# A change to a kernel

A Trainium2 kernel in raw Bass. Each change is traced through the code before it is run; then its result is given, and at the end why.

## The inputs

From the reference program:

~~~python
D_MODEL = 1024
BATCH = 1
SEQ = 512
DEPTH = 1
CHUNK = 64
Q_BLOCK = 128
SB_HEADS = 8
SB_HEAD_DIM = 64
DA_HEADS = 4
DA_HEAD_DIM = 64
SB_WIDTH = SB_HEADS * SB_HEAD_DIM
DA_WIDTH = DA_HEADS * 2 * DA_HEAD_DIM
IN_WIDTH = 3 * SB_WIDTH + 3 * DA_WIDTH
N_BRANCH = 2
ROPE_THETA = 500000.0
ROPE_DIM = DA_HEAD_DIM // 4
D_FF = ((8 * D_MODEL // 3 + 255) // 256) * 256
EPS = 1e-6
NEG_INF = -1e30
DEPTH_2 = 2
N_A_LAYERS = DEPTH_2 // 2
N_B_LAYERS = DEPTH_2 - N_A_LAYERS
CONV_WIDTH = 31
FOX_HEADS = 16
FOX_HEAD_DIM = D_MODEL // FOX_HEADS
MEM_LEN = 256
MEM_HEADS = 4
MEM_HEAD_DIM = D_MODEL // MEM_HEADS
D_FF_2 = 4 * D_MODEL
RMS_EPS = 1e-6
LN_EPS = 1e-5
_drawn_inputs = setup_inputs
def setup_inputs(seed=0):
    out = dict(first_inputs(seed))
    for name, value in second_inputs(seed + 1).items():
        if name != "x":
            out[name + "_2"] = value
    return out
def setup_inputs(seed=0):
    import zlib
    import numpy as np
    out = dict(_drawn_inputs(seed))
    spreads = {}
    factors = {'g_mix': 2.729,
     'g_q': 4.988,
     'g_k': 6.311,
     'lam_q1': 8.0,
     'lam_k2': 3.271,
     'g_sub': 5.567,
     'b_gate': 8.0,
     'g_ffn': 4.05,
     'norm_mix_g_2': 4.217,
     'norm_mem_g_2': 8.0,
     'norm_memsrc_g_2': 8.0,
     'conv_pw1_b_2': 8.0,
     'conv_dw_b_2': 5.806,
     'conv_ln_g_2': 3.746,
     'conv_ln_b_2': 8.0,
     'conv_pw2_b_2': 3.119,
     'kv_norm_g_2': 7.291,
     'norm_ff_g_2': 3.988}
    for name, (base, spread) in spreads.items():
        noise = np.random.default_rng([zlib.crc32(name.encode()), seed]).standard_normal(out[name].shape)
        drawn = base * np.exp(spread * noise) if base else spread * noise
        out[name] = __import__('jax').numpy.asarray(drawn.astype(out[name].dtype))
    for name, factor in factors.items():
        out[name] = (out[name] * factor).astype(out[name].dtype)
    return out
~~~

## The kernel

This version passes the check below. Parts that the changes do not touch are left out, as marked.

~~~python
from contextlib import ExitStack
import numpy as np
import concourse.bass as bass
from concourse import mybir
P = 128
T = 512
D = 1024
KD = D // P
QB = T // P
MEM = 256
MB = MEM // P
FF1 = 2816
FF1_TILES = FF1 // P
# ... lines 14 to 16 left out
FOX_PAIRS = D // P
# ... lines 18 to 26 stand in the diff
EPS = 1e-6
# ... lines 28 to 41 left out
COL = {}
_n = 0
for _name, _rows in VECTORS:
    COL[_name] = _n
# ... lines 46 to 50 left out
VEC_COLS = 4 * P
# ... lines 52 to 62 left out
    before = (row < col).astype(np.float32)
# ... lines 64 to 68 left out
    for base in (0, 64):
        for half in (0, 8):
            cos[base + half:base + half + 8] = np.cos(ang)
            sin[base + half:base + half + 8] = np.sin(ang) if half else -np.sin(ang)
    first = np.concatenate([later, before, half_mean, cos, sin], 1)
# ... lines 74 to 92 left out
    def count(self, n, each=1):
        if self.turn is None:
            return n * each
        return self.turn * (self.per * each) + n * each
    def loop(self, eng, turns, per):
        assert per % 2 == 0
        return _Loop(self, eng, turns, per)
# ... lines 100 to 129 left out
def pick(x, i):
    if isinstance(i, int):
        return x[:, i]
    v = x[:, bass.ds(i, 1)]
    if len(v.shape) == 2:
        return v
    names = "abc"[:len(v.shape) - 2]
# ... lines 137 to 142 stand in the diff
        def at(name, kb, shape, dt=F32):
            return nc.alloc_sbuf_tensor_at("m_" + name, shape, dt, offset=BASE + int(kb * 1024))
        X = at("x", 0, [P, KD, T])
        HH = at("h_hi", 16, [P, KD, T], F32R)
        HL = at("h_lo", 32, [P, KD, T], F32R)
        RAW = at("raw", 48, [P, 2, KD, P])
        WH = at("w_hi", 56, [P, 2, KD, P], F32R)
        WL = at("w_lo", 64, [P, 2, KD, P], F32R)
# ... lines 151 to 156 left out
        FH = at("f_hi", 80, [P, 8, T], F32R)
# ... lines 158 to 165 stand in the diff
        MROWS = at("mem_rows", 186, [P, MB, D])
        CA = at("conv_a", 186, [P, T])
# ... lines 168 to 186 left out
        KT = [at(f"mem_k{i}", 144 + 16 * i, [P, KD, MEM]) for i in range(2)]
# ... lines 188 to 196 stand in the diff
        COS = at("cos", 146, [P, T])
# ... lines 198 to 207 left out
        QN, KN, VN, Q, K, V, ON = staging("a", 150)
        QR, KR = at("da_q_turned", 178, [P, T]), at("da_k_turned", 182, [P, T])
# ... lines 210 to 215 left out
        RS = at("rs", 180, [P, T])
# ... lines 217 to 241 left out
        ST = at("stats", 199, [P, 64])
# ... lines 243 to 259 left out
        VEC = at("vec", 202.75, [P, VEC_COLS])
# ... lines 261 to 267 left out
        SBK = BANKS[2:6]
# ... lines 269 to 285 left out
                return self.made[name]
# ... lines 287 to 293 stand in the diff
              "conv_pw1_w_2", "conv_pw2_w_2", "fox_wq_2", "fox_wo_2"]}
# ... lines 295 to 297 left out
        def _(sp):
            U = Units()
            def load(*halves):
                n = U.take()
                if n >= 2:
                    sp.wait_ge(s.w_lo, U.count(n - 1))
# ... lines 304 to 306 left out
            def unit(w, col, k0=0, nk=KD, width=P):
                h = nk - 4
                c = slice(col, col + width) if isinstance(col, int) else bass.ds(col, width)
                load((0, w[:, k0:k0 + 4, c]), (4, w[:, k0 + 4:k0 + 4 + h, c]))
# ... lines 311 to 323 left out
            def da_turned(n, t):
                x, turned, done = ((QN, QR, s.da_qr), (KN, KR, s.da_kr))[t]
# ... lines 326 to 360 left out
            def square(w, k0=0, nk=KD):
                with U.loop(sp, 4, 2) as i:
# ... lines 363 to 408 stand in the diff
            def memory_and_mlp(layer):
                square(W["mem_wq_2"][layer])
# ... lines 411 to 433 left out
        def _(pool):
            finals = [KD]
# ... lines 436 to 521 left out
        def _(act):
# ... lines 523 to 530 left out
                def f():
                    v = U.n + 2 + j
                    act.wait_ge(raw_in[v % 2], 32 * (v // 2 + 1))
                    act.wait_ge(s.unit_done, U.n)
                    act.activation(home[0][:, v % 2], RAW[:, v % 2], ACT.Copy).then_inc(s.w_hi, 1)
# ... lines 536 to 558 left out
            def gained(m, gains):
                act.wait_ge(s.x_final, finals[0] + m + 1)
                for g, hi, _ in gains:
                    act.activation(pick(hi, m), pick(X, m), ACT.Identity, scale=span(VEC[:], m + g, 1))\
                        .then_inc(s.xg_hi, 1)
# ... lines 564 to 611 left out
                def f():
                    act.wait_ge(sem_in, n + 1)
                    act.activation(dst[:].rearrange("p a b -> p (a b)"), src[:], ACT.Copy).then_inc(sem_out, 1)
# ... lines 615 to 646 left out
                    def f():
                        for g in range(3):
                            act.wait_ge(s.sb_spm, p * 8 + (4 * e + g + 2))
                            act.activation(sb_part(SPH[e], g), SP[e][g][:], ACT.Copy).then_inc(s.sb_sh, 1)
# ... lines 651 to 684 left out
                def f():
                    w = (b + 1) * P
                    act.wait_ge(s.da_tr, n * 4 + (b + 1))
                    act.activation(PT[:, b % 2, 0:w], TR[:, 0:w], ACT.Copy).then_inc(s.da_pt, 1)
# ... lines 689 to 716 left out
            first = da_pieces(0, None)
# ... lines 718 to 723 left out
            with U.loop(act, 4, 2) as i:
                for j in range(2):
# ... lines 726 to 731 left out
                    def merged(bank, free):
                        act.wait_ge(s.mg_f, m + 1)
                        act.activation(pick(MGH, m), pick(GATES, m), ACT.Copy).then_inc(s.mg_hi, 1)
                    step(merged, [act.drain, sigmoids])
            def idle(units):
                with U.loop(act, units // 2, 2):
                    step(None)
                    step(None)
# ... lines 740 to 782 stand in the diff
                    act.wait_ge(s.cv_u, m + 1)
                for j in range(first, last):
                    if j >= 4:
                        act.wait_ge(s.cv_added, m * (SUM_TAPS - 1) + max(j - 4, 1))
                    elif not at_start:
                        act.wait_ge(s.cv_added, (m - 1) * (SUM_TAPS - 1) + SUM_TAPS - 4 + j)
                    k = TAPS - beside - n + j
# ... lines 790 to 817 stand in the diff
                    act.activation(DIAG[:, j, :], IDENT, ACT.Identity, scale=VEC[:, c:c + 1])\
# ... lines 819 to 830 stand in the diff
                    act.wait_ge(s.ln_sq_used, k - 1)
                act.activation((LG, CA)[k % 2][:], CV[:, k, :], ACT.Square).then_inc(s.ln_sq, 1)
            norm(eps=EPSL, src=OB)
            for k in range(KD):
# ... lines 835 to 837 left out
                act.activation((LY, CG)[k % 2][:], H32[:, k % 2, :], ACT.Silu,
# ... lines 839 to 846 stand in the diff
                def ex(b):
                    act.wait_ge(s.me_nm, y + b + 1)
                    act.activation(MP[:, b % 2, :], SBK[b % 2][:, 0:MEM], ACT.Exp, scale=1.0 / 16,
                                   bias=ST[:, b:b + 1], accum_out=ST[:, 8 + b:9 + b]).then_inc(s.me_exp, 1)
                def pt(b):
                    act.wait_ge(s.me_tr, y + b + 1)
                    act.activation(MPT[:, b % 2, :], TR[:, 0:MEM], ACT.Copy).then_inc(s.me_pt, 1)
                def oh():
                    act.wait_ge(s.me_av, y + QB)
                    for t, bank in enumerate((OB, SBK[2])):
                        act.activation(OH[:, 2 * n + t, :], bank[:], ACT.Copy).then_inc(s.me_oh, 1)
# ... lines 858 to 872 left out
            def mlp(gains):
                for g in range(FF2_GROUPS):
                    with U.loop(act, 4, 2) as i:
                        for j in range(2):
                            n = relus[0]
                            def hidden(bank, free):
                                act.wait_ge(s.rl_full, i * 2 + (n + j + 1))
                                act.activation(pick(FH, i * 2 + j), F[:, j, :], ACT.Copy).then_inc(s.rl_hi, 1)
# ... lines 881 to 892 left out
            def left_rows():
                act.wait_ge(s.y_turned, 4)
                for b in range(QB):
                    act.activation(YR[:, b, 0:T], SBK[b][:], ACT.Copy).then_inc(s.y_copied, 1)
            for layer in range(2):
# ... lines 898 to 904 left out
                mlp([(COL["kv_norm_g_2"], HKH, HKL), (COL["norm_mix_g_2"] + KD, HH, HL)])
# ... lines 906 to 918 stand in the diff
                def fox_high(p):
                    def oh():
                        act.wait_ge(s.fx_av, p * 2 + 2)
                        act.activation(pick(FOH, p), OB[:], ACT.Copy).then_inc(s.fx_oh, 1)
                    return [] if p is None else [oh]
                def fox_split(p):
                    def f():
# ... lines 926 to 928 left out
                        act.activation(FQH[:], FQN[:], ACT.Copy).then_inc(s.fx_hi, 1)
                        act.activation(FKH[:], FKN[:], ACT.Copy).then_inc(s.fx_hi, 1)
                    return f
                def fox_pieces(p, prev, more=True):
                    def ex(x):
                        def f():
                            w = (x // 2 + 1) * P
                            act.wait_ge(s.fx_nm, p * 8 + (x + 1))
                            act.activation(FP[:, x % 2, 0:w], SBK[x % 4][:, 0:w], ACT.Exp, scale=-1.0,
                                           bias=ST[:, x:x + 1], accum_out=ST[:, 8 + x:9 + x]).then_inc(s.fx_exp, 1)
                        return f
                    def pt(g):
                        def f():
                            n = sum(x // 2 + 1 for x in FOX_TURNS[g])
                            act.wait_ge(s.fx_tr, p * 6 + (g + 1))
                            act.activation(fox_pt(FOX_TURNS[g][0], 0, n), TR[:, 0:n * P], ACT.Copy).then_inc(s.fx_pt, 1)
# ... lines 945 to 966 left out
        def _(dve):
# ... lines 968 to 974 left out
                def f():
                    v = U.n + 2 + j
                    dve.wait_ge(s.w_hi, v + 1)
                    dve.tensor_tensor(home[1][:, v % 2], RAW[:, v % 2], home[0][:, v % 2].bitcast(F32), ALU.subtract)\
                        .then_inc(s.w_lo, 1)
# ... lines 980 to 1071 left out
                def f():
                    for i, (full, hi, lo) in enumerate(((QN, QH, QL), (KN, KH, KL))):
                        dve.wait_ge(s.sb_hi, p * 2 + (i + 3))
                        dve.tensor_tensor(lo[p % 2][:], full[:], hi[p % 2][:].bitcast(F32), ALU.subtract)\
                            .then_inc(s.sb_cur, 1)
# ... lines 1077 to 1087 left out
                    def f():
                        for g in range(3):
                            dve.wait_ge(s.sb_sh, p * 6 + (3 * e + g + 1))
                            dve.tensor_tensor(SPL[e][g][:], SP[e][g][:], sb_part(SPH[e], g).bitcast(F32),
                                              ALU.subtract).then_inc(s.sb_sl, 1)
# ... lines 1093 to 1133 left out
                    def f():
                        dve.wait_ge(s.da_rs, n * 2 + (t + 1))
                        dve.tensor_tensor((Q, K)[t][:], (QN, KN)[t][:], RSD[t][:], ALU.mult).then_inc(s.da_cur, 1)
                        dve.drain()
# ... lines 1138 to 1229 left out
            def to_stream(final=True, bias=None, gains=(), pieces=None, ahead=False, third=None):
                base = highs[0]
# ... lines 1232 to 1245 left out
                with U.loop(dve, 2 if ahead else 4, 2) as i:
                    for j in range(2):
                        m = i * 2 + (4 + j if ahead else j)
                        step(residual(m, final, bias, gains, base), pieces(m) if pieces else ())
                        gained(m, gains, base)
# ... lines 1251 to 1276 stand in the diff
                return VEC[:, c:c + 1]
            def taps(m, first, last):
                done = DVE_TAPS * m
                for j in range(first, last):
# ... lines 1281 to 1283 left out
                    if j >= 2:
                        dve.wait_ge(s.cv_tap, done + j - 1)
# ... lines 1286 to 1292 left out
            def tile_done(m, n):
                x = CV[:, m, :]
                dve.wait_ge(s.cv_tap, DVE_TAPS * m + n)
                dve.wait_ge(s.cv_added, m * (SUM_TAPS - 1) + (SUM_TAPS if m < KD - 1 else SUM_TAPS_LAST) - 1)
# ... lines 1297 to 1299 left out
                if m == KD - 1:
                    dve.drain()
                    dve.wait_ge(s.cv_pe, 1)
                    last = dve.tensor_tensor(x, GB[0][:], x, ALU.add)
# ... lines 1304 to 1310 stand in the diff
                    dve.scalar_tensor_tensor(out=up, in0=CA[:], scalar=span(VEC[:], m + COL["conv_pw1_b_2"], 1),
                                             in1=CG[:], op0=ALU.add, op1=ALU.mult).then_inc(s.cv_u, 1)
                    dve.drain()
                def chunk(j):
                    def f():
                        if prev is None:
                            return
                        taps(prev, cut[j], cut[j + 1])
# ... lines 1319 to 1330 stand in the diff
                conv_steps(m, m - 1)
            taps(KD - 1, 0, TAPS - PE_TAPS_LAST - SUM_TAPS_LAST)
            tile_done(KD - 1, TAPS - PE_TAPS_LAST - SUM_TAPS_LAST)
            dve.wait_ge(s.ln_mean, 1)
            for k in range(KD):
                dve.tensor_tensor(CV[:, k, :], CV[:, k, :], TR[:], ALU.subtract).then_inc(s.ln_c, 1)
# ... lines 1337 to 1427 left out
            for layer in range(2):
# ... lines 1429 to 1434 left out
                normed()
# ... lines 1436 to 1458 stand in the diff
                    dve.drain()
                    dve.tensor_tensor(rest, OB[:], high.bitcast(F32), ALU.subtract)
                    dve.tensor_scalar(high_rows, high.bitcast(F32), part[0], None, ALU.mult)
# ... lines 1462 to 1468 stand in the diff
                            dve.wait_ge(s.fx_hi, p * 2 + (i + 1))
                            dve.tensor_tensor(lo[:], full[:], hi[:].bitcast(F32), ALU.subtract).then_inc(s.fx_cur, 1)
# ... lines 1471 to 1520 left out
        def _(pe):
# ... lines 1522 to 1570 left out
                def f():
                    pe.wait_ge(s.x_right_in, 16 * (QB + 2))
                    if k >= 6:
                        pe.wait_ge(s.x_final, k - 5)
                    x_columns(k)
# ... lines 1576 to 1594 left out
                def f():
                    pe.wait_ge(sem_in, need)
                    for b in range(QB):
                        last = turn(dst[:, b * P:(b + 1) * P], src[:, b * P:(b + 1) * P])
                    last.then_inc(sem_out, 1)
                return f
            def turned_o(src, sem_in, need, sem_out, dst=TR):
                def f():
                    pe.wait_ge(sem_in, need)
                    for b in range(QB):
                        last = turn(dst[:, b * P:(b + 1) * P], src[:, b, :])
                    last.then_inc(sem_out, 1)
# ... lines 1607 to 1827 left out
            done = 0
            for tiles1 in (8, 8, 6):
# ... lines 1830 to 1844 left out
                elif done == 8:
                    pe.wait_ge(s.mem_sumsq, 1)
# ... lines 1847 to 1868 stand in the diff
                first, last = isinstance(m, int) and m == 0, isinstance(m, int) and m == KD - 1
                return pe.matmul(TR[:], MEAN, pick(CV, m), start=first, stop=last)
            def last_taps():
                pe.wait_ge(s.cv_u, KD)
                pe.wait_ge(s.cv_diag, PE_TAPS_LAST)
                for j in range(PE_TAPS_LAST):
# ... lines 1875 to 1916 stand in the diff
                    def f():
# ... lines 1918 to 1973 left out
            for layer in range(2):
                memory_attention(layer)
                mlp()
                if layer == 1:
# ... lines 1978 to 1995 stand in the diff
                            pe.wait_ge(s.fx_out, p)
# ... lines 1997 to 2043 left out
                            7.5: [tr(3)], 8.5: [tr(4)], 9.5: [tr(5)], 10.5: [av(1)]}
# ... lines 2045 to 2051 stand in the diff
                hooks = {h * 0.75: fs for h, fs in fox_hooks(FOX_PAIRS - 1, FOX_PAIRS - 2).items()}
                square_behind(FOH, FOL, s.fx_out, 0, hooks, 7, FOX_HOME, SBK[0],
# ... lines 2054 to 2064 left out
            assert U.n == TOTAL, (U.n, TOTAL)
# ... lines 2066 to 2072 stand in the diff
    kept = {name: a for name, a in inputs.items() if name not in PACKED}
# ... lines 2074 to 2081 left out
~~~

## The check

Each version is built for the chip and then run in the instruction-level simulator with its race detector on. The run must end, and the outputs must be finite and agree with the reference within bounds. A version can fail by a data race, a semaphore race, a deadlock, NaN or inf, wrong values, a read of memory that it has not written, or a refusal by the build. The simulator fills memory that was never written with NaN and refuses most reads of bytes that still belong to an earlier tile.

## Change 1, to the kernel above

~~~diff
--- before.py
+++ after.py
@@ -18,9 +18,15 @@
 FOX_HEADS = 16
 MEM_HEADS = 4
 TAPS = 31
-SUM_TAPS = 12
+SUM_TAPS = 13
 SUM_TAPS_LAST = 8
 PAD = TAPS - 1
+MEM_UNITS = 32
+MEM_LAYER = MEM_UNITS // 2
+MEM_SPLIT_FIRST = 4
+MEM_TILES = ((0, 4),) + tuple((3 * m + 1, 3 * m + 4) for m in range(1, KD))
+MEM_TAIL = MEM_TILES[-1][1]
+MEM_TURN = 5
 PE_TAPS_LAST = 9
 FIRST_LOADS = 13
 LOWEST = -3e38
@@ -137,6 +143,12 @@
     return v.rearrange(f"p o {' '.join(names)} -> p (o {names[0]}) {' '.join(names[1:])}")
 def span(x, start, size):
     return x[:, start:start + size] if isinstance(start, int) else x[:, bass.ds(start, size)]
+def mem_unit(i):
+    layer, n = divmod(i, MEM_LAYER)
+    return layer, n // 2, n % 2 == 0
+def mem_evac(i):
+    layer, n = divmod(i, MEM_LAYER)
+    return (2 * layer + n // 8) * 6 + (n % 8 // 2 if n % 2 == 0 else 4)
 def build(nc, A, out, stop=None):
     with ExitStack() as ctx:
         BASE = (nc.sbuf_base + 63) // 64 * 64
@@ -158,8 +170,14 @@
         FL = at("f_lo", 96, [P, 8, T], F32R)
         SG = at("f_gate", 112, [P, 2, T])
         F = at("f_full", 116, [P, 2, T])
-        MN = [at("mn0", 112, [P, KD, MEM]), at("mn1", 72, [P, KD, MEM])]
-        MW = [at(f"mem_w{i}", kb, [P, KD, P]) for i, kb in enumerate((128, 132, 136, 140, 106, 190))]
+        MNH = at("mn_hi", 72, [P, KD, MEM], F32R)
+        MNL = at("mn_lo", 112, [P, KD, MEM], F32R)
+        MW = [at(f"mem_w{i}", kb, [P, D]) for i, kb in enumerate((128, 136, 104, 207, 190))]
+        MWH = [at(f"mem_w_high{i}", kb, [P, D], F32R) for i, kb in enumerate((128, 136, 104, 207, 190))]
+        MWL = [at(f"mem_w_low{i}", kb, [P, D], F32R) for i, kb in enumerate((132, 140, 108, 211, 215))]
+        SW = [at(f"mem_raw{i}", 144 + 4 * i, [P, D]) for i in range(3)]
+        SWL = [at(f"mem_raw_lo{i}", 144 + 4 * i, [P, D], F32R) for i in range(3)]
+        SWH = [at(f"mem_raw_hi{i}", 156 + 4 * i, [P, D], F32R) for i in range(2)]
         CV = at("conv", 80, [P, KD, T])
         UP = at("padded", 96, [P, PAD + T])
         DIAG = at("tap_diagonals", 99, [P, PE_TAPS_LAST, P])
@@ -188,9 +206,9 @@
         MV = [at(f"mem_v{i}", 152 + 16 * i, [P, MB, D]) for i in range(2)]
         MGH = at("merged_hi", 144, [P, KD, T], F32R)
         MGL = at("merged_lo", 160, [P, KD, T], F32R)
-        MX = at("mem_cols", 144, [P, KD, MEM])
-        ACCM = at("mem_sumsq", 152, [P, MEM])
-        RSM = at("mem_rs", 153, [P, MEM])
+        MX = at("mem_cols", 168, [P, KD, MEM])
+        ACCM = at("mem_sumsq", 166, [P, MEM])
+        RSM = at("mem_rs", 167, [P, MEM])
         LATER = at("later", 144, [P, P])
         BEFORE = at("before", 144.5, [P, P])
         HALF_MEAN = at("half_mean", 145, [P, P])
@@ -287,7 +305,9 @@
         s = Sems()
         raw_in = [s.raw_in0, s.raw_in1]
         bank_free = [s.bank_free0, s.bank_free1]
-        mw_in = [s.mw_in0, s.mw_in1, s.mw_in2, s.mw_in3, s.mw_in4, s.mw_in5]
+        mw_in = [s.mw_in0, s.mw_in1, s.mw_in2, s.mw_in3, s.mw_in4]
+        sw_io = [s.sw_io0, s.sw_io1, s.sw_io2]
+        mem_low = nc.dram_tensor("mem_low", (MEM_UNITS, P, D), F32, kind="Internal").ap()
         W = {n: A[n].rearrange("l (k p) n -> l p k n", p=P) for n in
              ["w_in", "w_branch_a", "w_branch_b", "w_gate", "w_out", "w_ffn_gate", "w_ffn_up",
               "w_ffn_down", "mem_wq_2", "mem_wk_2", "mem_wv_2", "mem_wo_2", "ff_w1_2", "ff_w2_2",
@@ -363,46 +383,75 @@
                     for j in range(2):
                         unit(w, i * (2 * P) + j * P, k0, nk)
             square(W["w_out"][0])
-            def mem_load(slot, name, layer, m):
-                c = slice(m * P, (m + 1) * P) if isinstance(m, int) else bass.ds(m * P, P)
-                for k0 in (0, 4):
-                    sp.dma_start(MW[slot][:, k0:k0 + 4, :], W[name][layer][:, k0:k0 + 4, c]).then_inc(mw_in[slot], 16)
-            MEM_KINDS = (("mem_wk_2", 0), ("mem_wv_2", 0), ("mem_wk_2", 1))
+            def mem_source(i):
+                layer, q, key = mem_unit(i)
+                if key:
+                    return W["mem_wk_2"][layer][:, :, q * P:(q + 1) * P]
+                return W["mem_wv_2"][layer][:, 2 * (q % 4):2 * (q % 4) + 2, q // 4 * T:(q // 4 + 1) * T]
+            def mem_raw(i, dst, done):
+                w = mem_source(i)
+                sp.dma_start(dst[:].rearrange("p (a b) -> p a b", a=w.shape[1]), w).then_inc(done, 16)
+            def split_in(i):
+                if i >= 3:
+                    sp.wait_ge(sw_io[i % 3], 32 * (i // 3))
+                mem_raw(i, SW[i % 3], sw_io[i % 3])
+            def split_out(i):
+                sp.wait_ge(s.sw_lo, i + 1)
+                sp.dma_start(mem_low[i], SWL[i % 3][:].bitcast(F32)).then_inc(sw_io[i % 3], 16)
+            ffn = U.n
+            split_at = {}
+            for i in range(MEM_UNITS):
+                split_at.setdefault(ffn + MEM_SPLIT_FIRST + 2 * i + 1, []).append(lambda i=i: split_in(i))
+                split_at.setdefault(ffn + MEM_SPLIT_FIRST + 2 * i + 6, []).append(lambda i=i: split_out(i))
+            def splits():
+                for f in split_at.pop(U.n, ()):
+                    if U.n == ffn + MEM_SPLIT_FIRST + 1:
+                        sp.wait_ge(s.unit_done, ffn)
+                    f()
+            def mem_load(i):
+                if i >= len(MW):
+                    sp.wait_ge(s.mem_done, i - len(MW) + 1)
+                mem_raw(i, MW[i % len(MW)], mw_in[i % len(MW)])
+                sp.dma_start(MWL[i % len(MW)][:].bitcast(F32), mem_low[i]).then_inc(mw_in[i % len(MW)], 16)
+            def ffn_unit(name, m, k0=0, nk=KD):
+                splits()
+                unit(W[name][0], m * P, k0, nk)
             for g0, tiles in ((0, 8), (8, 8), (16, 6)):
-                with U.loop(sp, tiles // 2, 4) as i:
-                    for j in range(2):
-                        unit(W["w_ffn_gate"][0], i * (2 * P) + (g0 + j) * P)
-                        unit(W["w_ffn_up"][0], i * (2 * P) + (g0 + j) * P)
+                for m in range(g0, g0 + tiles):
+                    ffn_unit("w_ffn_gate", m)
+                    ffn_unit("w_ffn_up", m)
                 if g0 == 16:
-                    for slot, (name, layer) in enumerate(MEM_KINDS):
-                        mem_load(slot, name, layer, 0)
-                    mem_load(3, "mem_wv_2", 1, 0)
-                square(W["w_ffn_down"][0], g0, tiles)
+                    for i in range(2):
+                        mem_load(i)
+                for m in range(KD):
+                    ffn_unit("w_ffn_down", m, g0, tiles)
             def conv_loads(m):
-                unit(W["conv_pw1_w_2"][0], m * P)
-                unit(W["conv_pw1_w_2"][0], m * P + D)
-                if isinstance(m, int) and m == 0:
-                    sp.wait_ge(s.unit_done, U.n - 2)
-                    mem_load(4, "mem_wv_2", 1, 1)
-                    mem_load(5, "mem_wv_2", 1, 2)
-                    return
-                for slot, (name, layer) in enumerate(MEM_KINDS):
-                    sp.wait_ge(s.mem_done, slot + 1 if isinstance(m, int) else m * 3 + (slot + 1))
-                    mem_load(slot, name, layer, m)
+                for half in (0, D):
+                    splits()
+                    unit(W["conv_pw1_w_2"][0], m * P + half)
             conv_loads(0)
+            sp.wait_ge(s.unit_done, U.n - 2)
+            mem_load(2)
             conv_loads(1)
-            with U.loop(sp, KD - 2, 2) as i:
-                conv_loads(i + 2)
+            while split_at:
+                for f in split_at.pop(min(split_at)):
+                    f()
+            for i in range(3):
+                sp.wait_ge(sw_io[i], 32 * ((MEM_UNITS - 1 - i) // 3 + 1))
+            mem_load(3)
+            mem_load(4)
+            for m in range(2, KD):
+                for i in range(*MEM_TILES[m - 2]):
+                    if i + len(MW) < MEM_UNITS:
+                        mem_load(i + len(MW))
+                conv_loads(m)
             for j in range(2):
+                for i in range(*MEM_TILES[KD - 2 + j]):
+                    if i + len(MW) < MEM_UNITS:
+                        mem_load(i + len(MW))
                 unit(W["conv_pw2_w_2"][0], j * P)
-            sp.wait_ge(s.mem_done, 6)
-            mem_load(3, "mem_wv_2", 1, 3)
-            mem_load(4, "mem_wv_2", 1, 6)
-            mem_load(5, "mem_wv_2", 1, 7)
-            sp.wait_ge(s.mem_done, 25)
-            mem_load(0, "mem_wv_2", 1, 4)
-            sp.wait_ge(s.mem_done, 26)
-            mem_load(1, "mem_wv_2", 1, 5)
+            for i in range(MEM_TAIL + len(MW), MEM_UNITS):
+                mem_load(i)
             with U.loop(sp, 3, 2) as i:
                 for j in range(2):
                     unit(W["conv_pw2_w_2"][0], i * (2 * P) + (2 + j) * P)
@@ -740,43 +789,65 @@
             last_sums([(COL["g_ffn"], HH, HL)])
             norm()
             done = 0
+            ffn = U.n
+            def split_high():
+                i, odd = divmod(U.n - 1 - ffn - MEM_SPLIT_FIRST, 2)
+                if odd or not 0 <= i < MEM_UNITS:
+                    return
+                act.wait_ge(sw_io[i % 3], 32 * (i // 3) + 16)
+                if i >= 2:
+                    act.wait_ge(s.sw_lo, i - 1)
+                act.activation(SWH[i % 2][:], SW[i % 3][:], ACT.Copy).then_inc(s.sw_hi, 1)
+            def memory_high(k, layer):
+                c = COL["norm_memsrc_g_2"] + KD * layer + k
+                act.activation(MNH[:, k, :], MX[:, k, :], ACT.Identity, scale=VEC[:, c:c + 1]).then_inc(s.mn, 1)
             for tiles1 in (8, 8, 6):
-                with U.loop(act, tiles1 // 2, 4) as i:
-                    for j in range(2):
-                        def silu(bank, free):
-                            act.wait_ge(s.ff_scaled, i * 2 + (done + j + 1))
-                            act.activation(SG[:, j, :], SG[:, j, :], ACT.Silu).then_inc(s.ff_gate, 1)
-                        def hidden(bank, free):
-                            act.wait_ge(s.ff_full, i * 2 + (done + j + 1))
-                            act.activation(pick(FH, i * 2 + j), F[:, j, :], ACT.Copy).then_inc(s.ff_hi, 1)
-                        step(silu)
-                        step(hidden)
+                for i in range(tiles1):
+                    j = i % 2
+                    def silu(bank, free):
+                        act.wait_ge(s.ff_scaled, done + i + 1)
+                        act.activation(SG[:, j, :], SG[:, j, :], ACT.Silu).then_inc(s.ff_gate, 1)
+                    def hidden(bank, free):
+                        act.wait_ge(s.ff_full, done + i + 1)
+                        act.activation(FH[:, i, :], F[:, j, :], ACT.Copy).then_inc(s.ff_hi, 1)
+                    step(silu)
+                    split_high()
+                    step(hidden)
+                    split_high()
                 done += tiles1
                 if done == tiles1:
                     for k in range(KD // 2):
                         act.wait_ge(s.mem_turned, k + 1)
                         act.activation(MX[:, 2 * k:2 * k + 2, :].rearrange("p a b -> p (a b)"), SBK[k][:], ACT.Copy)\
                             .then_inc(s.mem_cols, 1)
-                    idle(8)
                 elif done < FF1_TILES:
                     norm(dst=RSM)
-                    idle(8)
-            def memory_high(m):
-                def f():
-                    for layer in range(2):
-                        act.activation(pick(MN[layer], m), pick(MX, m), ACT.Identity,
-                                       scale=span(VEC[:], m + COL["norm_memsrc_g_2"] + KD * layer, 1)).then_inc(s.mn, 1)
-                return [f]
-            act.wait_ge(s.ff_lo, FF1_TILES)
-            act.wait_ge(s.mem_normed, KD)
-            last_sums([(COL["norm_mix_g_2"], HH, HL)], memory_high)
-            def mem_key(layer, m, q, bank):
-                act.wait_ge(s.mem_done, q + 1)
-                act.activation(pick(KT[layer], m), bank[:, 0:MEM], ACT.Copy).then_inc(s.mem_out, 1)
-            def mem_value(layer, m, q, bank):
-                act.wait_ge(s.mem_done, q + 1)
-                o = MV[layer][:, :, m * P:(m + 1) * P] if isinstance(m, int) else MV[layer][:, :, bass.ds(m * P, P)]
-                act.activation(o, bank[:, 0:MEM].rearrange("p (a b) -> p a b", b=P), ACT.Copy).then_inc(s.mem_out, 1)
+                else:
+                    act.wait_ge(s.ff_lo, FF1_TILES)
+                    act.wait_ge(s.mem_normed, KD)
+                gains = [(COL["norm_mix_g_2"], HH, HL)]
+                for m in range(KD):
+                    if done < FF1_TILES:
+                        step(None)
+                    else:
+                        step(lambda bank, free: gained(m, gains), [lambda: memory_high(m, 0)])
+                    split_high()
+            finals[0] += KD
+            def mem_high(i):
+                w = i % len(MW)
+                act.wait_ge(mw_in[w], 32 * (i // len(MW) + 1))
+                act.activation(MWH[w][:], MW[w][:], ACT.Copy).then_inc(s.sw_hi, 1)
+            def mem_out(i):
+                layer, q, key = mem_unit(i)
+                if key:
+                    act.wait_ge(s.mem_done, i + 1)
+                    c = q % 2 * MEM
+                    act.activation(KT[layer][:, q, :], SBK[3][:, c:c + MEM], ACT.Copy).then_inc(s.mem_out, 1)
+                elif q % 4 == 3:
+                    act.wait_ge(s.mem_done, i + 1)
+                    for b in range(MB):
+                        act.activation(MV[layer][:, b, q // 4 * T:(q // 4 + 1) * T], SBK[1 + b][:], ACT.Copy)\
+                            .then_inc(s.mem_out, 1)
             def products(m, first, last, n=SUM_TAPS, beside=0):
                 at_start = isinstance(m, int) and m == 0
                 if first == 0:
@@ -790,28 +861,25 @@
                     act.activation(PROD[j % 4][:], UP[:, k:k + T], ACT.Identity,
                                    scale=span(VEC[:], m + (TAP_COL + KD * k), 1)).then_inc(s.cv_prod, 1)
             def conv_steps(m):
-                first = isinstance(m, int) and m == 0
-                q = 0 if first else m * 3 + 3
-                if first:
+                if m == 0:
                     norm()
                 else:
                     products(m - 1, 0, SUM_TAPS // 2)
+                    for i in range(*MEM_TILES[m - 1]):
+                        mem_out(i)
+                if m == MEM_TURN:
+                    act.wait_ge(s.mem_done, MEM_LAYER)
+                    for k in range(KD):
+                        memory_high(k, 1)
                 step(None)
-                if not first:
+                for i in range(*MEM_TILES[m]):
+                    mem_high(i)
+                if m > 0:
                     products(m - 1, SUM_TAPS // 2, SUM_TAPS)
                 step(None)
-                if not first:
-                    mem_key(0, m, q, SBK[1])
                 act.wait_ge(s.cv_g, m + 1)
                 act.activation(CG[:], CG[:], ACT.Sigmoid, bias=span(VEC[:], m + (COL["conv_pw1_b_2"] + KD), 1))\
                     .then_inc(s.cv_sig, 1)
-                if first:
-                    mem_key(0, m, q, SBK[1])
-                mem_value(0, m, q + 1, SBK[2])
-                mem_key(1, m, q + 2, SBK[3])
-                if first:
-                    for j in range(3):
-                        mem_value(1, j, 3 + j, SBK[1 + j])
             def last_diagonals():
                 for j in range(PE_TAPS_LAST):
                     c = TAP_COL + KD * (TAPS - PE_TAPS_LAST + j) + KD - 1
@@ -819,12 +887,15 @@
                         .then_inc(s.cv_diag, 1)
             conv_steps(0)
             last_diagonals()
-            conv_steps(1)
-            with U.loop(act, KD - 2, 2) as i:
-                conv_steps(i + 2)
+            for m in range(1, KD):
+                conv_steps(m)
+            for i in range(MEM_TAIL, MEM_TAIL + 4):
+                mem_high(i)
             products(KD - 1, 0, SUM_TAPS_LAST, SUM_TAPS_LAST, PE_TAPS_LAST)
-            for j in range(3):
-                mem_value(1, 3 + j, 27 + j, SBK[1 + j])
+            for i in range(MEM_TILES[-1][0], MEM_TAIL + 4):
+                mem_out(i)
+            for i in range(MEM_TAIL + 4, MEM_UNITS):
+                mem_high(i)
             for k in range(KD):
                 act.wait_ge(s.ln_c, k + 1)
                 if k >= 2:
@@ -839,8 +910,8 @@
                                bias=VEC[:, COL["conv_ln_b_2"] + k:COL["conv_ln_b_2"] + k + 1]).then_inc(s.ln_y, 1)
                 act.drain()
                 act.activation(OH[:, k, :], (LY, CG)[k % 2][:], ACT.Copy).then_inc(s.ln_hi, 1)
-            for j in range(2):
-                mem_value(1, 6 + j, 30 + j, SBK[1 + j])
+            for i in range(MEM_TAIL + 4, MEM_UNITS):
+                mem_out(i)
             last_sums([(COL["norm_mem_g_2"], HH, HL)], conv=True)
             def memory_pieces(layer, n):
                 y = 16 * layer + 4 * n
@@ -906,13 +977,13 @@
                 norm()
                 def forget(bank, free):
                     l = [LF[0:FOX_HEADS, i, :] for i in range(4)]
-                    act.wait_ge(s.fg_z, 1)
+                    act.wait_ge(s.fg, 1)
                     act.activation(l[0], l[2], ACT.Abs, bias=FGB[0:FOX_HEADS])
                     act.activation(l[3], l[2], ACT.Identity, bias=FGB[0:FOX_HEADS])
                     act.drain()
                     act.activation(l[0], l[0], ACT.Exp, scale=-1.0)
                     act.drain()
-                    act.activation(l[1], l[0], ACT.Ln, bias=1.0).then_inc(s.fg_parts, 1)
+                    act.activation(l[1], l[0], ACT.Ln, bias=1.0).then_inc(s.fg, 1)
                 step(forget)
                 act.wait_ge(s.sel_in, 16)
                 act.activation(SEL[:], SELB[:], ACT.Copy).then_inc(s.sel_hi, 1)
@@ -1251,26 +1322,47 @@
             to_stream(gains=[(COL["g_ffn"], HH, HL)])
             normed()
             done = 0
+            ffn = U.n
+            def split_low():
+                i, odd = divmod(U.n - 2 - ffn - MEM_SPLIT_FIRST, 2)
+                if odd or not 0 <= i < MEM_UNITS:
+                    return
+                dve.wait_ge(s.sw_hi, i + 1)
+                dve.tensor_tensor(SWL[i % 3][:], SW[i % 3][:], SWH[i % 2][:].bitcast(F32), ALU.subtract)\
+                    .then_inc(s.sw_lo, 1)
+            def memory_low(k, layer):
+                c = COL["norm_memsrc_g_2"] + KD * layer + k
+                dve.wait_ge(s.mn, KD * layer + k + 1)
+                dve.scalar_tensor_tensor(out=MNL[:, k, :], in0=MX[:, k, :], scalar=VEC[:, c:c + 1],
+                                         in1=MNH[:, k, :].bitcast(F32), op0=ALU.mult, op1=ALU.subtract)\
+                    .then_inc(s.mn_lo, 1)
             for tiles1 in (8, 8, 6):
-                with U.loop(dve, tiles1 // 2, 4) as i:
-                    for j in range(2):
-                        def hidden(bank, free):
-                            f = F[:, j, :]
-                            dve.wait_ge(s.ff_gate, i * 2 + (done + j + 1))
-                            dve.tensor_tensor(f, SG[:, j, :], bank[:], ALU.mult).then_inc(free, 1)
-                            dve.drain()
-                            dve.tensor_tensor(f, f, RS[:], ALU.mult).then_inc(s.ff_full, 1)
-                            dve.drain()
-                            dve.wait_ge(s.ff_hi, i * 2 + (done + j + 1))
-                            dve.tensor_tensor(pick(FL, i * 2 + j), f, pick(FH, i * 2 + j).bitcast(F32),
-                                              ALU.subtract).then_inc(s.ff_lo, 1)
-                        step(scaled(SG[:, j, :], None, s.ff_scaled))
-                        step(hidden)
+                for i in range(tiles1):
+                    j = i % 2
+                    def hidden(bank, free):
+                        f = F[:, j, :]
+                        dve.wait_ge(s.ff_gate, done + i + 1)
+                        dve.tensor_tensor(f, SG[:, j, :], bank[:], ALU.mult).then_inc(free, 1)
+                        dve.drain()
+                        dve.tensor_tensor(f, f, RS[:], ALU.mult).then_inc(s.ff_full, 1)
+                        dve.drain()
+                        dve.wait_ge(s.ff_hi, done + i + 1)
+                        dve.tensor_tensor(FL[:, i, :], f, FH[:, i, :].bitcast(F32), ALU.subtract).then_inc(s.ff_lo, 1)
+                    step(scaled(SG[:, j, :], None, s.ff_scaled))
+                    split_low()
+                    step(hidden)
+                    split_low()
                 done += tiles1
-                if done < FF1_TILES:
-                    to_stream(final=False)
-                else:
-                    to_stream(gains=[(COL["norm_mix_g_2"], HH, HL)])
+                final = done == FF1_TILES
+                gains = [(COL["norm_mix_g_2"], HH, HL)] if final else []
+                base = highs[0]
+                highs[0] += KD * len(gains)
+                for m in range(KD):
+                    step(residual(m, final, None, gains, base))
+                    gained(m, gains, base)
+                    if final:
+                        memory_low(m, 0)
+                    split_low()
             dve.memset(UP[:, 0:PAD], 0.0)
             DVE_TAPS = TAPS - SUM_TAPS
             def column(c):
@@ -1304,7 +1396,7 @@
                 last.then_inc(s.cv_tile, 1)
                 dve.drain()
             def conv_steps(m, prev):
-                cut = [0, 8, 14, DVE_TAPS]
+                cut = [0, 8, 13, DVE_TAPS]
                 def gated():
                     up = UP[:, PAD:PAD + T]
                     dve.wait_ge(s.cv_sig, m + 1)
@@ -1319,12 +1411,15 @@
                     return f
                 if prev is None:
                     normed()
-                step(scaled(CA[:]), [chunk(0)])
+                step(scaled(CA[:]), [chunk(0)] + ([memory_lows] if m == MEM_TURN else []))
                 step(scaled(CG[:], None, s.cv_g), [chunk(1)])
                 chunk(2)()
                 if prev is not None:
                     tile_done(prev, DVE_TAPS)
                 gated()
+            def memory_lows():
+                for k in range(KD):
+                    memory_low(k, 1)
             conv_steps(0, None)
             conv_steps(1, 0)
             for m in range(2, KD):
@@ -1436,23 +1531,23 @@
                 def forget(bank, free):
                     dve.tensor_tensor(LF[0:FOX_HEADS, 2, :], bank[0:FOX_HEADS, :], RS[0:FOX_HEADS, :], ALU.mult)\
                         .then_inc(free, 1)
-                    dve.drain().then_inc(s.fg_z, 1)
+                    dve.drain().then_inc(s.fg, 1)
                 step(forget)
-                dve.wait_ge(s.fg_parts, 1)
+                dve.wait_ge(s.fg, 2)
                 l = [LF[0:FOX_HEADS, i, :] for i in range(4)]
                 dve.scalar_tensor_tensor(out=l[3], in0=l[3], scalar=0.0, in1=l[1], op0=ALU.min, op1=ALU.subtract)\
-                    .then_inc(s.fg_log, 1)
+                    .then_inc(s.fg, 1)
                 def forget_rows():
-                    dve.wait_ge(s.fg_turned, 1)
+                    dve.wait_ge(s.fg, 4)
                     dve.wait_ge(s.zeroed, 3)
                     logs = TR[:, 0:QB * FOX_HEADS].rearrange("p (a b e) -> p a b e", b=FOX_PAIRS, e=2)
                     for e in range(2):
                         for part in range(2):
                             c = 64 * e + 8 * part
                             last = dve.tensor_scalar(LFT[:, :, c:c + FOX_PAIRS], logs[:, :, :, e], -1.0, None, ALU.mult)
-                    last.then_inc(s.fg_rows, 1)
+                    last.then_inc(s.fg, 1)
                 def forget_parts():
-                    dve.wait_ge(s.fg_sums, 1)
+                    dve.wait_ge(s.fg, 6)
                     rest, high_rows, high = LF[:, 0, :], LF[:, 1, :], LF[:, 3, :].bitcast(F32R)
                     part = [VEC[:, COL["part"] + i:COL["part"] + i + 1] for i in range(2)]
                     dve.tensor_copy(high, OB[:])
@@ -1462,7 +1557,7 @@
                     dve.drain()
                     dve.wait_ge(s.sel_hi, 1)
                     dve.scalar_tensor_tensor(out=CP[:], in0=rest, scalar=part[1], in1=high_rows, op0=ALU.mult,
-                                             op1=ALU.add).then_inc(s.fg_ready, 1)
+                                             op1=ALU.add).then_inc(s.fg, 1)
                 def fox_current(p):
                     def f():
                         for i, (full, hi, lo) in enumerate(((FQN, FQH, FQL), (FKN, FKH, FKL))):
@@ -1847,22 +1942,32 @@
                     mean_of(ACCM, s.mem_ms)
                 square(FH, FL, s.ff_lo, done, tiles1)
                 done += tiles1
-            def mem_ready(slot, nth, q):
-                pe.wait_ge(mw_in[slot], nth * 32 + 32)
-                if not isinstance(q, int) or q >= 3:
-                    pe.wait_ge(s.mem_out, q - 2)
-            def mem_key(layer, slot, nth, q, bank):
-                mem_ready(slot, nth, q)
-                for k in range(KD):
-                    last = pe.matmul(bank[:, 0:MEM], MW[slot][:, k, :], MN[layer][:, k, :], start=(k == 0),
-                                     stop=(k == KD - 1))
-                last.then_inc(s.mem_done, 1)
-            def mem_value(layer, slot, nth, q, bank):
-                mem_ready(slot, nth, q)
-                for b in range(MB):
+            def mem_product(i):
+                layer, q, key = mem_unit(i)
+                w = i % len(MW)
+                if i % MEM_LAYER == 0:
+                    pe.wait_ge(s.mn_lo, KD * (layer + 1))
+                pe.wait_ge(s.sw_hi, MEM_UNITS + i + 1)
+                high, low = (x[w][:].rearrange("p (a b) -> p a b", b=P if key else T) for x in (MWH, MWL))
+                if key:
+                    if i >= 4:
+                        pe.wait_ge(s.mem_out, mem_evac(i - 4) + 1)
+                    c = q % 2 * MEM
                     for k in range(KD):
-                        last = pe.matmul(bank[:, b * P:(b + 1) * P], MN[layer][:, k, b * P:(b + 1) * P],
-                                         MW[slot][:, k, :], start=(k == 0), stop=(k == KD - 1))
+                        for a, b in ((high, MNH), (high, MNL), (low, MNH)):
+                            last = pe.matmul(SBK[3][:, c:c + MEM], a[:, k, :], b[:, k, :],
+                                             start=(k == 0 and a is high and b is MNH), stop=(k == KD - 1 and a is low))
+                else:
+                    if q % 4 == 0 and i >= 8:
+                        pe.wait_ge(s.mem_out, mem_evac(i - 2) + 2)
+                    for j in range(2):
+                        k = 2 * (q % 4) + j
+                        for t in range(MB):
+                            c = slice(t * P, (t + 1) * P)
+                            for a, b in ((MNH, high), (MNH, low), (MNL, high)):
+                                last = pe.matmul(SBK[1 + t][:], a[:, k, c], b[:, j, :],
+                                                 start=(k == 0 and a is MNH and b is high),
+                                                 stop=(k == KD - 1 and a is MNL))
                 last.then_inc(s.mem_done, 1)
             def conv_mean(m):
                 pe.wait_ge(s.cv_tile, m + 1)
@@ -1875,42 +1980,35 @@
                     k = TAPS - PE_TAPS_LAST + j
                     mm = pe.matmul(GB[0][:], DIAG[:, j, :], UP[:, k:k + T], start=(j == 0), stop=(j == PE_TAPS_LAST - 1))
                 mm.then_inc(s.cv_pe, 1)
-            def conv_units(m, prev=None, before=None):
-                if prev is None:
+            def conv_units(m):
+                if m == 0:
                     first_unit(HH, HL, hook=3)
                 else:
                     full(HH, HL)
                 full(HH, HL)
-                q = 0 if prev is None else m * 3 + 3
-                if prev is None:
-                    pe.wait_ge(s.mn, 2 * KD)
-                mem_key(0, 0, m, q, SBK[1])
-                mem_value(0, 1, m, q + 1, SBK[2])
-                if before is not None:
-                    conv_mean(before)
-                mem_key(1, 2, m, q + 2, SBK[3])
+                for i in range(*MEM_TILES[m]):
+                    mem_product(i)
+                    if m >= 2 and i == MEM_TILES[m][0]:
+                        conv_mean(m - 2)
             conv_units(0)
-            for j in range(3):
-                mem_value(1, 3 + j, 0, 3 + j, SBK[1 + j])
             pe.wait_ge(s.rs, norms[0])
-            conv_units(1, 0)
-            conv_units(2, 1, 0)
-            with U.loop(pe, KD - 3, 2) as i:
-                conv_units(i + 3, i + 2, i + 1)
-            mem_value(1, 3, 1, 27, SBK[1])
-            mem_value(1, 0, KD, 28, SBK[2])
+            for m in range(1, KD):
+                conv_units(m)
+            for i in range(MEM_TAIL, MEM_TAIL + 2):
+                mem_product(i)
             conv_mean(KD - 2)
             last_taps()
-            mem_value(1, 1, KD, 29, SBK[3])
+            for i in range(MEM_TAIL + 2, MEM_TAIL + 4):
+                mem_product(i)
             conv_mean(KD - 1).then_inc(s.ln_mean, 1)
             for k in range(KD):
                 pe.wait_ge(s.ln_sq, k + 1)
                 mm = pe.matmul(OB[:], MEAN, (LG, CA)[k % 2][:], start=(k == 0), stop=(k == KD - 1))
                 mm.then_inc(s.ms if k == KD - 1 else s.ln_sq_used, 1)
-            mem_value(1, 4, 1, 30, SBK[1])
-            mem_value(1, 5, 1, 31, SBK[2])
+            for i in range(MEM_TAIL + 4, MEM_UNITS):
+                mem_product(i)
             square_paired(OH, OL, s.ln_lo)
-            pe.wait_ge(s.mem_out, 4 * KD)
+            pe.wait_ge(s.mem_out, mem_evac(MEM_UNITS - 1) + 2)
             def memory_hooks(layer, n, first):
                 y = 16 * layer + 4 * n
                 def sc(b):
@@ -1978,18 +2076,18 @@
                     break
                 first_unit(HKH, HKL, gains=2)
                 def forget_turned():
-                    pe.wait_ge(s.fg_log, 1)
+                    pe.wait_ge(s.fg, 3)
                     for b in range(QB):
                         last = turn(TR[:, b * FOX_HEADS:(b + 1) * FOX_HEADS],
                                     LF[0:FOX_HEADS, 3, b * P:(b + 1) * P], IDENT[0:FOX_HEADS, 0:FOX_HEADS])
-                    last.then_inc(s.fg_turned, 1)
+                    last.then_inc(s.fg, 1)
                 def forget_sums():
-                    pe.wait_ge(s.fg_rows, 1)
+                    pe.wait_ge(s.fg, 5)
                     for b in range(QB):
                         for j in range(b + 1):
                             last = pe.matmul(OB[:, b * P:(b + 1) * P], LFT[:, j, :],
                                              ONES if j < b else UPTO, start=(j == 0), stop=(j == b))
-                    last.then_inc(s.fg_sums, 1)
+                    last.then_inc(s.fg, 1)
                 def fox_hooks(p, prev):
                     def vt():
                         if not isinstance(p, int) or p > 0:
@@ -2045,7 +2143,7 @@
                 pe.wait_ge(s.xg_lo, lows[0])
                 keys = [plain(), lambda hooks: full(HKH, HKL, None, hooks), lambda hooks: full(HKH, HKL, None, hooks)]
                 group(keys, {4: [forget_turned], 7: [forget_sums]})
-                pe.wait_ge(s.fg_ready, 1)
+                pe.wait_ge(s.fg, 7)
                 group(keys, fox_hooks(0, None))
                 for p in range(1, FOX_PAIRS - 1):
                     group(keys, fox_hooks(p, p - 1))
@@ -2066,7 +2164,7 @@
 def kernel(**inputs):
     import concourse.bacc as bacc
     from concourse.bass_utils import run_bass_kernel_spmd
-    nc = bacc.Bacc("TRN2", target_bir_lowering=False, num_devices=1)
+    nc = bacc.Bacc("TRN2", target_bir_lowering=False, num_devices=1, dynamic_dma_scratch_size=4096)
     arrays, aps = {}, {}
     constants = dict(zip(("always", "first", "narrow", "heads"), shape_constants()))
     constants["vectors"] = parameter_columns(inputs)
~~~

### Trace

1. Inventory, in diff order.
- Constants: SUM_TAPS 12 to 13 (DVE_TAPS 19 to 18); MEM_UNITS 32, MEM_TILES, MEM_TAIL 25, MEM_TURN 5.
- Helpers `mem_unit` and `mem_evac`.
- SBUF: MNH at 72, MNL at 112, five slots MW/MWH/MWL, SW/SWL at 144-156, SWH at 156-164; MX, ACCM and RSM move to 168, 166 and 167.
- Semaphores `sw_io`, and DRAM `mem_low`.
- SP: splits during the FFN, then reloads. ACT: `split_high`, `memory_high`, `mem_high`, `mem_out`. DVE: `split_low`, `memory_low`, cut 13.
- PE: `mem_product` on SBK[1], SBK[2] and halves of SBK[3].
- `fg_*` merged into `fg`; DMA scratch 4096.

2. Does one `fg` admit a wrong increment? DVE makes it 1. ACT waits 1 and makes 2; DVE waits 2 and makes 3; PE waits 3 and makes 4. DVE waits 4 and makes 5; PE waits 5 and makes 6; DVE waits 6 and makes 7, for which PE waits. Each increment follows the preceding wait, so the chain is serial.

3. Split pipeline indices. SP loads i at ffn+5+2i, ACT splits after unit ffn+5+2i, DVE at ffn+6+2i, and SP stores at ffn+10+2i. For i=0 that is 5, 5, 6, 10; for i=15 it is 35, 35, 36, 40; for i=31 it is 67, 67, 68, 72. FFN has 44+24=68 units, so ACT and DVE reach their last trips. `conv_loads` reaches 71, and `while split_at` flushes 72.

4. `sw_io` counts. Input i waits `32*(i//3)`, which needs both earlier DMAs of that slot. ACT waits 16 more. The output waits `sw_lo`, itself behind ACT's read of the landed input, so the two DMAs never mix their partial counts. SWH[i%2] is reused only after `sw_lo >= i-1`. The first input also waits `unit_done, ffn`, releasing the merged operands at 144-176.

5. Are the `mem_low` reads ordered? Load 0 follows output 0's completion, seen by input 3; load 1 follows input 4's wait; load 2 follows input 5's. Loads 3 onward follow the full waits: slots 0 and 1 reach 32*11, slot 2 reaches 32*10. Closed by `sp.wait_ge(sw_io[i], ...)`.

6. Layer turn. At m=5 ACT waits `mem_done` 16 before rewriting MNH. DVE waits `mn` 9..16 before MNL, and product 16 waits `mn_lo` 16. MX is finished before MV[1] is first written at i=23. That reuse is ordered.

7. Evacuation values. Keys 0,2,4,6 give evacs 0..3, and value 7 gives 4 and 5. Product 9 waits 6; product 17 waits `mem_evac(15)+2 = 12`; the final wait is 24. These agree with ACT's order. Value start is only at q%4==0, j=0, high by high; stop is at k=7.

8. Does PE share bank SBK[3] with ACT? Product 0 writes columns 0:256 and product 2 writes 256:512. `mem_out(0)` waits only `mem_done >= 1`, while product 2 has no `mem_out` wait, since `i >= 4` guards it. ACT's preceding taps depend on conv scaling, not on product 2. ACT may therefore read one half while PE writes the other. The Trainium skill's PSUM page states that two engines on one bank and quadrant collide even at disjoint columns. Products 4 and 6 repeat it in tile 1; product 4 itself is safe from `mem_out(2)` because `mem_high(4)` follows that evacuation on ACT. The removed code gave each key its own bank.

9. Tail buffers. Products 25..28 precede `ln_mean`; products 29, 30, 31 are issued after the LN square matmuls. They read MNL at 112-120 and slots 4, 0, 1. Slots 0 and 1 cover 128-144 with both halves. Earlier, layer 0 used 112-120 and was finished before LN, slots 0..3 at 128-144 were finished before LN, and only slots at 106-110 and 190-194, with MN[1] at 72-80, served the last two products.

10. Where can OH and OL lie? Their allocation lines are left out. Each holds eight [P,T] fp32 tiles, 16 KiB, going by `OH[:, k, :]`. ACT and DVE fill them during LN for `square_paired(OH, OL, s.ln_lo)`. X is at 0-16. HH/HL at 16-48 are rewritten by that same group's `last_sums`, and weights use 48-72. MN[1] was live at 72-80, MW[4] at 106-110, and K/V occupy 144-176. RS at 180, CA at 186 and ST at 199 leave no 16 KiB gap above. CV at 80-96 could at best host one of them tile by tile. So at least one lies in 110-144 in the passing kernel. Any 16 KiB span there meets 112-120 or 128-144, since only 8 KiB (120-128) lies between.

11. Does a line close that overlap? ACT's OH write follows `ms` and the norm. PE increments `ms` before issuing product 29. ACT calls `mem_out(i)` for the tail only after all OH writes, and SP's loads only wait for earlier products. No printed wait ties an OH or OL write to `mem_done` 30..32. An LN tile may be written while product 29 reads MNL, or while product 30 reads 128-136. This rests on inferred addresses but reaches an unordered write and read.

12. Space: slot 4's low half ends at 219 KiB = 224256 bytes past BASE. 224 KiB less 4096 scratch is 225280, leaving about 1,000 for what else lies below BASE, whose value is not printed. No refusal follows. PE operands are SBUF F32R written by ACT or DVE, legal for matmul.

13. Taps: cut [0,8,13,18] covers 18 taps, and 13 summed taps make 31. The last tile uses 9+8+14. The waits use SUM_TAPS symbolically.

14. Ranking: the bank-3 half sharing comes first, from conv tile 0; the tail overwrite of MNL or slots 0/1 comes second. Both are accesses that nothing orders. The forecast is a data race.

Verdict before the run: it fails with a data race (chance of passing: 22 in 100).

### Result

The version failed with a data race.

~~~text
PsumBankConflict: PSUM bank conflict (core 0): Activation READ(bank5) and the earlier PE WRITE(bank5) both use PSUM bank 5, partitions 0-31, and nothing orders them: the earlier instruction is PE instruction #3548 and engine Activation is only synchronized with PE instructions through #3512.
Prior Instruction I-12852 :  PE Matmult out=[dt.float32@bank5_set+256:[[512, 128], [1, 256]]] in=[dt.float32r@m_mn_hi_65_set+1792:[[2048, 128], [1, 256]], dt.float32r@m_mem_w_low2_79_set+896:[[1024, 128], [1, 128]]] start_tensor_calc=False stop_tensor_calc=True tile_size=(128, 128) tile_position=(0, 0)  update:S[mem_done]++1
Current Instruction I-3880 : ACT Activation wait:S[mem_done]>=1 out=[dt.float32@m_mem_k0_120_set:[[2048, 128], [1, 256]]] in=[dt.float32@bank5_set:[[512, 128], [1, 256]], 0, 1, 0] func=ActivationFunctionType.Copy  update:S[mem_out]++1
~~~

## Trying a fix

Step 8 found it: ACT's `mem_out(0)` waits only for `mem_done` 1 while product 2, which nothing orders against it, writes bank5 at `+256`. The pairs 4/6, 10/12, 16/18, 22/24, 24/26 and 26/28 repeat it. Steps 10 and 11 likely add the tail reads under OH and OL.

~~~diff
--- before.py
+++ after.py
@@ -841,5 +841,6 @@
                 layer, q, key = mem_unit(i)
                 if key:
-                    act.wait_ge(s.mem_done, i + 1)
+                    held = next(((b - 1) // 2 * 2 for a, b in MEM_TILES if a <= i < b), i)
+                    act.wait_ge(s.mem_done, held + 1)
                     c = q % 2 * MEM
                     act.activation(KT[layer][:, q, :], SBK[3][:, c:c + MEM], ACT.Copy).then_inc(s.mem_out, 1)
@@ -1952,5 +1953,5 @@
                 if key:
                     if i >= 4:
-                        pe.wait_ge(s.mem_out, mem_evac(i - 4) + 1)
+                        pe.wait_ge(s.mem_out, mem_evac(i - (2 if i > MEM_TAIL else 4)) + 1)
                     c = q % 2 * MEM
                     for k in range(KD):
@@ -1999,5 +2000,5 @@
             conv_mean(KD - 2)
             last_taps()
-            for i in range(MEM_TAIL + 2, MEM_TAIL + 4):
+            for i in range(MEM_TAIL + 2, MEM_UNITS):
                 mem_product(i)
             conv_mean(KD - 1).then_inc(s.ln_mean, 1)
@@ -2006,6 +2007,4 @@
                 mm = pe.matmul(OB[:], MEAN, (LG, CA)[k % 2][:], start=(k == 0), stop=(k == KD - 1))
                 mm.then_inc(s.ms if k == KD - 1 else s.ln_sq_used, 1)
-            for i in range(MEM_TAIL + 4, MEM_UNITS):
-                mem_product(i)
             square_paired(OH, OL, s.ln_lo)
             pe.wait_ge(s.mem_out, mem_evac(MEM_UNITS - 1) + 2)
~~~

Each key evacuation now waits for the last key of its tile, and the next tile's weights are split only behind it; keys 26, 28 and 30 wait for the key before them. Products 29 to 31 precede `ln_mean`, so their reads end before OH and OL are filled. Product 9 still waits for `mem_out(7)`, which ACT reaches only in tile 3, so a deadlock that the race hid, or an overlap with a left-out buffer, may remain. Chance of passing: 60 in 100.

The patched version passed the check.

The run confirms that the two key waits together end the `SBK[3]` conflict in the simulator (not run on a chip), and that the feared deadlock at product 9 does not occur. They cure the fault and give up overlap between key evacuations and later key products. Moving products 29 to 31 ahead of `ln_mean` guesses at the left-out addresses of OH and OL; its need is not proven, since no run tested it alone.

## Why change 1 failed

The deciding rule is in the Trainium skill's PSUM page: two engines that access one bank and quadrant at the same time collide even at disjoint columns, raising an error and mostly returning wrong reads. The fault is therefore real on a chip whenever the two accesses overlap in time. The code before this change rotated three banks with `pe.wait_ge(s.mem_out, q - 2)`.

The trace in hindsight. The forecast before the first run was right, and step 8 decided it. One side remark is false: step 12 says that PE's operands are written by ACT or DVE, but the low halves `MWL` are written by DMA, in `sp.dma_start(MWL[i % len(MW)][:].bitcast(F32), mem_low[i])`, from values that DVE had written to `SWL`. It does not touch the verdict.

Steps 10 and 11, the second fault, rest on the left-out addresses of OH and OL. The first run stopped earlier, and the patched version had already placed products 29 to 31 before `ln_mean`. Neither run therefore confirms or refutes it.

To carry over. When a change packs two results into column halves of one PSUM bank, on the same quadrants, check that each matmul into the bank is ordered against the other half's pending evacuation, since disjoint columns do not separate two engines.
